# A change to a kernel

A Trainium2 kernel in raw Bass. Each change is traced through the code before it is run; then its result is given, and at the end why.

## The inputs

From the reference program:

~~~python
D_MODEL = 1024
BATCH = 1
SEQ = 1024
DEPTH = 1
D_LRU = 1024
LRU_HEADS = 16
LRU_BW = D_LRU // LRU_HEADS
RG_C = 8.0
CONV_K = 4
D_SSD = 1024
SSD_HEAD_DIM = 64
SSD_HEADS = D_SSD // SSD_HEAD_DIM
SSD_GROUPS = 4
SSD_STATE = 128
SSD_CHUNK = 128
SSD_CONV_DIM = D_SSD + 2 * SSD_GROUPS * SSD_STATE
D_MIX = D_LRU + D_SSD
IN_COLS = 2 * D_LRU + D_SSD + SSD_CONV_DIM + SSD_HEADS
MOE_GROUPS = 4
EXPERTS_PER_GROUP = 8
N_EXPERTS = MOE_GROUPS * EXPERTS_PER_GROUP
TOP_K = 2
D_EXPERT = 512
MOE_BLOCK = 128
EPS = 1e-6
kernel_name = "hybrid_rglru_ssd_hmoe_trunk"
~~~

The reference program's inputs, by name, type and shape:

~~~text
x: float32 [1, 1024, 1024]
norm_mix: float32 [1, 1024]
w_in: float32 [1, 1024, 5136]
lru_conv_w: float32 [1, 4, 1024]
lru_conv_b: float32 [1, 1024]
lru_wa: float32 [1, 16, 64, 64]
lru_ba: float32 [1, 16, 64]
lru_wx: float32 [1, 16, 64, 64]
lru_bx: float32 [1, 16, 64]
lru_lambda: float32 [1, 1024]
lru_norm: float32 [1, 1024]
ssd_conv_w: float32 [1, 4, 2048]
ssd_conv_b: float32 [1, 2048]
ssd_dt_bias: float32 [1, 16]
ssd_a_log: float32 [1, 16]
ssd_d: float32 [1, 16]
ssd_norm: float32 [1, 1024]
w_out: float32 [1, 2048, 1024]
norm_ffn: float32 [1, 1024]
w_coarse: float32 [1, 1024, 4]
b_coarse: float32 [1, 4]
w_fine: float32 [1, 4, 1024, 8]
b_fine: float32 [1, 4, 8]
w_gate: float32 [1, 32, 1024, 512]
w_up: float32 [1, 32, 1024, 512]
w_down: float32 [1, 32, 512, 1024]
final_norm: float32 [1024]
~~~

## The kernel

This version passes the check below. Parts that the changes do not touch are left out, as marked.

~~~python
from contextlib import ExitStack
import numpy as np
import concourse.bass as bass
from concourse import mybir
F32 = mybir.dt.float32
F32R = mybir.dt.float32r
I32 = mybir.dt.int32
ALU = mybir.AluOpType
ACT = mybir.ActivationFunctionType
AX_X = mybir.AxisListType.X
P = 128
D = 1024
SEQ = 1024
KT = D // P
TT = SEQ // P
NH = 16
HD = 64
NG = 4
CONV_K = 4
MG, EG = 4, 8
NE = MG * EG
DE = 512
# ... lines 23 to 32 left out
N_GR = 2 * len(TILES)
# ... lines 34 to 36 left out
NR = MG + NE
MAX_OVER = 15
NBLK = NE + MAX_OVER
NS_BLK = NE - 1
CH = KT + DE // P
KD = DE // P
HL = 6
GU_AT, DN_AT = KT - CH, KT
FINAL_AT = NS_BLK * CH + GU_AT
# ... lines 46 to 48 left out
for _n, _s in PV_SIZES.items():
    PV[_n] = sum(PV_SIZES[m] for m in list(PV_SIZES)[:list(PV_SIZES).index(_n)])
NPV = sum(PV_SIZES.values())
class Steps:
    def __init__(self, eng, sem):
        self.eng, self.sem, self.done, self.turn = eng, sem, 0, None
    def link(self, ins):
        ins.then_inc(self.sem, 1)
        self.done += 1
        self.eng.wait_ge(self.sem, self.done if self.turn is None else self.turn + self.done)
    def begin(self, i, per):
        self.turn, self.first, self.per = i * per, self.done, per
    def end(self, trips):
        assert self.done - self.first == self.per, (self.done - self.first, self.per)
        self.turn, self.done = None, self.first + trips * self.per
def link(eng, ins, sem, value):
    ins.then_inc(sem, 1)
    eng.wait_ge(sem, value)
# ... lines 67 to 69 left out
def overflow_blocks(eng, n_over, body):
    def some(lo, hi):
        with eng.Fori(lo, hi) as o:
            with eng.If(n_over > o):
                body(o)
    some(0, 3)
    with eng.If(n_over > 3):
        some(3, MAX_OVER)
def build(nc, a):
    with ExitStack() as ctx:
        def sb(name, shape, dt=F32):
            return ctx.enter_context(nc.sbuf_tensor(name, shape, dt))
        def sem(name):
            return ctx.enter_context(nc.semaphore(name))
        def dram(name, shape):
            return nc.dram_tensor(name, shape, F32).ap()
# ... lines 86 to 91 stand in the diff
        pv = sb("pv", [P, NPV])
        ident = sb("ident", [P, P])
        ones = sb("ones", [P, P])
        prep = sb("prep", [P, 4, 8])
        eps = sb("eps", [P, 2])
        stat = sb("stat", [P, 8, 16])
        cst = sb("cst", [P, 128 + 16 + 8 + 128])
        tri = sb("tri", [P, P])
        tab_i = sb("tab_i", [P, 2, NBLK], I32)
# ... lines 101 to 107 stand in the diff
            return stack.enter_context(nc.sbuf_tensor(name, shape, dt))
        XBX = hold(mixer, "XBX", [P, KT, SEQ])
        XBB = hold(mixer, "XBB", [P, KT, SEQ])
        XH = hold(mixer, "XH", [P, KT, SEQ], F32R)
        XL = hold(mixer, "XL", [P, KT, SEQ], F32R)
        T = hold(mixer, "T", [P, 8 * D])
        raw = hold(mixer, "raw", [P, RAW, GR])
# ... lines 115 to 130 left out
        xall = T[:, :].rearrange("p (t n) -> p t n", n=D)
        STATE, XW, XDT = (area(1024 * k, D) for k in range(3))
        BT, SM = area(3072, NG, P), area(3584, NG, P)
        LQ = [area(4096 + 1024 * q, KT, P) for q in range(2)]
        EAB, ACCL = area(6144, KT, P), area(7168, D)
        HRT = [area(1024 * s, D) for s in (0, 1, 3, 2, 4, 5, 6, 7)]
        area = area_of(M)
        TR, AA, TI, A2 = (area(1024 * k, D) for k in range(4))
        HRR = [area(4096 + 1024 * k, D) for k in range(2)]
# ... lines 140 to 142 left out
        H2, H2T = [area(0, D), area(1024, D)], area(2048, KT, P)
# ... lines 144 to 165 left out
        X2 = sb("X2", [P, TT, D])
        ring_dn = sb("ring_dn", [P, KD, D])
        split_b = sb("split_b", [P, 4, D], F32R)
        XB, YB, SGH = sb("XB", [P, D]), sb("YB", [P, D]), sb("SGH", [P, 2 * DE])
# ... lines 170 to 173 left out
        late = sb("late", [P, 8, D])
        XBS = [XB[:, :], late[:, 7, :]]
        ring_gu = sb("ring_gu", [P, KT, D])
# ... lines 177 to 184 left out
        nrow = stay[:, 2624:2624 + 2 * D + NR]
# ... lines 186 to 190 left out
        par_done, ones_ready, dg_ready, nm_mm = sems(
# ... lines 192 to 194 left out
        vr_ready, vt_mm, acs_mm, row_mm, sp_arg, sp_exp, dt_ready, scr_out = sems(
# ... lines 196 to 199 left out
        z_act, z_out, tap_u, u_ready, wblk_in, gt_mm, gate_act = sems(
# ... lines 201 to 216 left out
        pass_mm, last_mm, evac, x2_done, ss_mm, devo = sems(
            "pass_mm", "last_mm", "evac", "x2_done", "ss_mm", "devo")
# ... lines 219 to 223 left out
            def tile(*dims):
                n = int(np.prod(dims))
                t = region[:, at[0]:at[0] + n]
                at[0] += n
                assert at[0] <= region.shape[1]
                if len(dims) == 2:
                    return t.rearrange("p (a b) -> p a b", b=dims[1])
                if len(dims) == 3:
                    return t.rearrange("p (a b c) -> p a b c", b=dims[1], c=dims[2])
                return t
# ... lines 234 to 238 left out
        r_pos4, r_oh, r_pm = tile(MG), tile(MG), tile(4)
        r_fo, r_f, r_f2, r_pos8, r_o = tile(MG, EG), tile(EG), tile(EG), tile(EG), tile(EG)
        r_sum, r_pre = [tile(NE), tile(NE)], [tile(NE), tile(NE)]
        r_hit = tile(2, NE)
        tile = tiles_of(ring_gu[:, KT - 1, :])
        r_A = [tile(2, P), tile(2, P)]
        r_B = [tile(2, 2, NE), tile(2, 2, NE)]
        tile = tiles_of(late[:, 0:7, :].rearrange("p a n -> p (a n)"))
        r_exp, r_gw, r_w1 = tile(TT * (MG + 1)), tile(TT), tile(TT)
        r_tmp = tile(TT, 2, NE)
        r_cnt, r_nov, r_oinc, r_ost = tile(NE), tile(NE), tile(NE), tile(NE)
# ... lines 250 to 255 stand in the diff
            "rt_arg", "rt_exp", "rk_in", "rk_mm", "cnt_mm", "ab_in", "tab_used", "tab_ready")
        rank_bank = lambda t: 2 if t < TT - 1 else 0
        ov_in, ov_mm, ov_ready, xb_zero = sems("ov_in", "ov_mm", "ov_ready", "xb_zero")
        wch_in = [sem(f"wch_in{j}") for j in range(CH)]
        xb_in = [sem("xb_in0"), sem("xb_in1")]
        hi_made, lo_made, ch_used, xb_mm, xt_hi, xt_lo, sg_act, hid_ready = map(
            sem, ("hi_made", "lo_made", "ch_used", "xb_mm", "xt_hi", "xt_lo", "sg_act",
# ... lines 263 to 272 stand in the diff
        def param(name, i):
            return pv[:, PV[name] + i:PV[name] + i + 1]
        def xb(j):
            return XBX[:, j, :] if j < KT else XBB[:, j - KT, :]
        def chunk_of(c):
            return slice(c * P, (c + 1) * P)
        s3 = lambda t, n=P: t.rearrange("p (a n) -> p a n", n=n)
# ... lines 280 to 283 left out
        def _(sp):
            def x_tile(t):
                sp.dma_start(xall[:, t, :], a["x"][t]).then_inc(x_in[t], 16)
            def granule(at):
                if at < N_GR:
# ... lines 289 to 291 left out
                    source = a["win"][row]
                else:
                    source = a["wout"][at - N_GR]
                sp.dma_start(raw[:, at % RAW, :], source).then_inc(g_in[at % RAW], 16)
# ... lines 296 to 299 left out
            sp.dma_start(ident[:, :], a["ident"]).then_inc(const_in, 16)
# ... lines 301 to 319 left out
            for at in range(first_next):
                after(at)
                if at == 13:
                    sp.wait_ge(sp_exp, 5)
                    for rows, to in ((ACS, acs_d), (EA, ea_d)):
                        sp.dma_start(to.rearrange("c r l -> r c l"),
                                     rows.rearrange("r (c l) -> r c l", l=P)
                                     ).then_inc(scr_out, 16)
                if at == 20:
                    sp.wait_ge(scr_out, 32)
# ... lines 330 to 338 left out
            for i in range(KT):
# ... lines 340 to 349 left out
                if i < Z_LAST:
                    sp.wait_ge(z_act, i + 1)
                    sp.dma_start(z_d[i], TI).then_inc(z_out, 16)
# ... lines 353 to 358 left out
                if i >= Z_LAST:
                    sp.wait_ge(z_act, i + 1)
                    sp.dma_start(z_d[i], TI).then_inc(z_out, 16)
# ... lines 362 to 375 left out
            sp.wait_ge(z_out, 16 * 7)
# ... lines 377 to 388 left out
            for m in range(N_W):
# ... lines 390 to 394 left out
                for t in range(m - 2, m - 1) if 2 <= m < 7 else range(5, TT) if m == 7 else ():
                    sp.wait_ge(sqs, t + 1)
                    sp.wait_ge(ysl_done, t + 1)
                    sp.dma_start(X2[:, t, :], a["x"][t]).then_inc(x_in[t], 16)
                if m == 18:
                    sp.wait_ge(ss_mm, 2)
                    sp.wait_ge(yll_done, 8)
                    sp.dma_start(wr, a["wr"]).then_inc(late_in, 16)
                    sp.dma_start(nrow, a["nrow"].partition_broadcast(P)).then_inc(late_in, 16)
            sp.wait_ge(pass_mm, 16)
# ... lines 405 to 410 stand in the diff
            for j in range(KT, CH):
                sp.dma_start(ring[j], a["moe"][j]).then_inc(wch_in[j], 16)
            sp.wait_ge(tab_ready, 1)
            sp.wait_ge(xb_in[0], 16)
            sp.dma_start(ring[KT - 1], a["moe"][KT - 1]).then_inc(wch_in[KT - 1], 16)
            def load(j, e):
                sp.dma_start(ring[j], a["moe"][bass.ds(e * CH + j, 1)].rearrange(
                    "a p n -> p (a n)")).then_inc(wch_in[j], 16)
            for j in range(KT):
                sp.wait_ge(lo_made, j + 1)
                sp.dma_start(ring[j], a["moe"][CH + j]).then_inc(wch_in[j], 16)
            def block_loads(b, e, before):
                for j in range(KT):
                    sp.wait_ge(lo_made, b * CH + (GU_AT - CH + j + 1))
                    load(j, e)
                for j in range(KT, CH):
                    sp.wait_ge(lo_made, b * CH + (DN_AT - 2 * CH + j + 1))
# ... lines 428 to 433 stand in the diff
                before = sp.value_load(over_i[0:1, bass.ds(o, 1)], min_val=0, max_val=NE - 1)
                e = sp.value_load(over_i[0:1, bass.ds(o + 1, 1)], min_val=0, max_val=NE - 1)
                block_loads(o + NS_BLK, e, before)
            overflow_blocks(sp, n_over, overflow_block)
            before = sp.value_load(over_i[0:1, bass.ds(n_over, 1)], min_val=0, max_val=NE - 1)
            for j in range(KT):
                sp.wait_ge(lo_made, n_over * CH + (FINAL_AT - CH + j + 1))
                sp.dma_start(ring[j], a["moe"][(NE - 1) * CH + j]).then_inc(wch_in[j], 16)
            for j in range(KT, CH):
                sp.wait_ge(lo_made, n_over * CH + (FINAL_AT - KD + j - KT + 1))
                load(j, before)
# ... lines 445 to 459 stand in the diff
        def _(pe):
            def granule_mms(at, bank, halves, ks=range(KT // 2)):
                q, w = at % 2, at % SPL
                pe.wait_ge(g_lo, at + 1)
                for k in ks:
                    col = slice(k * P, (k + 1) * P)
                    kk = q * (KT // 2) + k
                    for n, (wp, x) in enumerate(((GH, XH), (GH, XL), (GL, XH))):
                        for h in halves:
                            mm = pe.matmul(ps[:, bank + h, :], wp[:, w, col],
# ... lines 470 to 476 left out
            def keep_warm(count, bank):
                for _ in range(count):
# ... lines 479 to 482 left out
            pe.wait_ge(dg_ready, 1)
# ... lines 484 to 486 left out
            mm.then_inc(nm_mm, 1)
            keep_warm(6, 5)
            for t in range(TT):
# ... lines 490 to 492 left out
                for k in range(KT):
                    mm = pe.transpose(ps[:, 2 * (t % 2) + k // 4, (k % 4) * P:(k % 4 + 1) * P],
                                      xn[t % 3][:, k * P:(k + 1) * P], ident[:, :])
# ... lines 496 to 671 left out
            def last_quarter(t, q):
                for k in (2 * q, 2 * q + 1):
                    if t == 0:
                        pe.wait_ge(g_lo, N_GR + W_ORDER.index(3 * KT + k) + 1)
# ... lines 676 to 680 left out
            def turn_x2(t, half):
                if half == 0:
                    wait(pe, x2t0, t)
                else:
                    pe.wait_ge(x2_done, t + 1)
                    wait(pe, x2t1, t)
                for k in range(4):
                    col = (4 * half + k) * P
                    mm = pe.transpose(ps[:, 4 + half, k * P:(k + 1) * P],
                                      X2[:, t, col:col + P], ident[:, :])
                mm.then_inc(tr1_mm if half else tr0_mm, 1)
# ... lines 692 to 702 left out
            def ranks(t):
# ... lines 704 to 706 left out
                else:
                    pe.wait_ge(x2_done, TT)
# ... lines 709 to 725 left out
            mm.then_inc(nm_mm, 1)
            for t in range(TT):
                if t >= 2:
                    pe.wait_ge(x2_done, t - 1)
# ... lines 730 to 733 left out
                if t >= 1:
                    if t == 1:
                        pe.wait_ge(wr_ready, 1)
# ... lines 737 to 756 left out
            def overflow_table():
                pe.wait_ge(ov_in, 1)
                for n in range(2 * TT):
                    mm = pe.matmul(ps[:, 7, 2 * NE:3 * NE], r_A2[:, n, :],
                                   r_B2[:, n, :, :].rearrange("p q e -> p (q e)"),
                                   start=(n == 0), stop=(n == 2 * TT - 1))
                mm.then_inc(ov_mm, 1)
            def turn_rows(buf, loads):
                pe.wait_ge(xb_in[buf], loads * 16)
# ... lines 766 to 768 left out
                mm.then_inc(xb_mm, 1)
            def split_product(bank, hi, lo, k, at, slot, last):
                pe.wait_ge(lo_made, at + 1)
                rows = slice(k * P, (k + 1) * P)
                for n, (x, w) in enumerate(((hi, WH), (hi, WL), (lo, WH))):
                    for h in range(2):
                        mm = pe.matmul(ps[:, bank + h, :], x[:, rows],
                                       w[slot % HL][:, h * 512:(h + 1) * 512],
                                       start=(k == 0 and n == 0), stop=(last and n == 2))
                mm.then_inc(ch_used, 1)
            def gate_up(b, at, slot, ks=range(KT)):
                pe.wait_ge(xt_lo, b + 1)
                wait(pe, hid_ready, b)
                for n, k in enumerate(ks):
                    split_product(0, XTH, XTL, k, at + n, slot + n, k == KT - 1)
            def down(b, at, slot):
                pe.wait_ge(ht_lo, b + 1)
                wait(pe, yb_act, b)
                for k in range(KD):
                    split_product(5, HTH, HTL, k, at + k, slot + k, k == KD - 1)
            def turn_hidden(b):
                pe.wait_ge(hid_ready, b + 1)
                for k in range(KD):
                    mm = pe.transpose(ps[:, 4, k * P:(k + 1) * P], HID[:, k * P:(k + 1) * P],
                                      ident[:, :])
# ... lines 794 to 797 left out
            gate_up(0, 0, 0)
            turn_rows(1, 1)
            turn_hidden(0)
            def turn(b, buf, loads):
                gate_up(b, b * CH + GU_AT, GU_AT)
                turn_rows(buf, loads)
                down(b - 1, b * CH + DN_AT - CH + KT, DN_AT - CH + KT)
# ... lines 805 to 810 stand in the diff
            turn(NS_BLK - 1, 1, NE // 2)
            n_over = pe.value_load(over_i[0:1, 17:18], min_val=0, max_val=MAX_OVER)
            def overflow_block(o):
                turn(o + NS_BLK, 1, o + (NE // 2 + 1))
            overflow_blocks(pe, n_over, overflow_block)
            last, at = n_over + NS_BLK, n_over * CH + FINAL_AT
            gate_up(last, at, GU_AT, range(KD))
            down(last - 1, at + KD, GU_AT + KD)
            gate_up(last, at + 2 * KD, GU_AT + 2 * KD, range(KD, KT))
            turn_hidden(last)
            down(last, at + 3 * KD, GU_AT + 3 * KD)
        @block.scalar
        def _(act):
            st = Steps(act, act_step)
            act.wait_ge(par_done, 1)
            act.activation(stat[:, 6, 0:1], eps[:, 0:1], ACT.Sqrt)
            def squares(t):
                act.wait_ge(x_in[t], 16)
                st.link(act.activation(junk, xall[:, t, :], ACT.Square,
                                       accum_out=stat[:, 0, t:t + 1]))
                act.activation(stat[:, 1, t:t + 1], stat[:, 0, t:t + 1], ACT.Sqrt,
                               bias=eps[:, 0:1], scale=1.0 / D).then_inc(dev_ready, 1)
            def upper(t):
                act.wait_ge(xt_ready, t + 1)
                act.activation(XH[:, :, t * P:(t + 1) * P], s3(pair(2 * (t % 2))), ACT.Copy
# ... lines 836 to 842 left out
            link(act, act.activation(VR, pair(4)[0:NH, :], ACT.Copy), vr_ready, 1)
            act.wait_ge(more_in, 32)
            st.link(act.activation(hrow[:, 1, :], hrow[:, 1, :], ACT.Exp))
            def conv_tile(j):
                act.wait_ge(g_used, AT["xbc", j] + 2)
                link(act, act.activation(xb(j), pair(2 * (j % 2)), ACT.Identity,
                                         bias=param("ssd_cb", j),
                                         scale=param("ssd_cw", 48 + j)), tap_x, j + 1)
# ... lines 851 to 864 left out
            act.activation(EA, pair(6)[0:NH, :], ACT.Exp).then_inc(sp_exp, 1)
# ... lines 866 to 868 left out
            act.wait_ge(scr_out, 32)
# ... lines 870 to 872 left out
            def z_tile(i, bank, scans):
                act.wait_ge(g_used, AT["z", i] + 2)
                wait(act, lru_done, scans)
                act.activation(TI, pair(bank), ACT.Silu).then_inc(z_act, 1)
            def square_lru(i):
                act.wait_ge(lru_g, i + 1)
                act.activation(AA, HRR[i % 2], ACT.Square).then_inc(sq_l, 1)
            def decay_exp(c):
                for q in range(2):
                    act.wait_ge(diff_ready, 2 * c + q + 1)
                    st.link(act.activation(LQ[q], LQ[q], ACT.Relu, scale=-1.0))
                    act.activation(LQ[q], LQ[q], ACT.Exp, scale=-1.0).then_inc(e_ready, 1)
            def lru_gates(i):
                one = slice(i, i + 1)
                wait(act, lru_g, i)
                for n, g in enumerate((0, 1) if i < Z_LAST else (1, 0)):
                    act.wait_ge(gt_mm, 2 * i + n + 1)
                    if g == 1:
                        act.wait_ge(z_out, 16 * (i + 1 if i < Z_LAST else i))
# ... lines 892 to 895 left out
                st.link(act.activation(AA, TR, ACT.Exp, bias=prep[:, 2, one],
                                       scale=prep[:, 2, one]))
                st.link(act.activation(TR, TR, ACT.Tanh, bias=prep[:, 3, one],
                                       scale=prep[:, 3, one]))
                link(act, act.activation(A2, AA, ACT.Square), a2_act, i + 1)
                act.wait_ge(m2_ready, i + 1)
                act.activation(A2, A2, ACT.Sqrt, bias=eps[:, 1:2]).then_inc(sq_act, 1)
                act.wait_ge(g_used, AT["g", i] + 2)
                act.activation(TR, pair(x_bank(i)), ACT.Gelu_apprx_tanh).then_inc(g_act, 1)
            def weigh_lru(p):
# ... lines 906 to 912 left out
                act.activation(YLH[:, p, :], HRT[p] if k < KT - 2 else HRR[k % 2], ACT.Copy,
                               scale=param("lru_norm", k)).then_inc(ylh_act, 1)
# ... lines 915 to 919 left out
            def lru_tap(i):
                act.wait_ge(g_used, AT["u", i] + 2)
                wait(act, hr_out, 16 * (i - 1))
                act.activation(HRR[i % 2], pair(y_bank(i)), ACT.Identity,
                               bias=param("lru_cb", i), scale=param("lru_cw", 24 + i)
# ... lines 925 to 947 left out
            def deviation(part, bank, count):
                act.wait_ge(ss_mm, count)
                act.activation(stat[:, 3, part], ps[:, bank, 0:TT], ACT.Sqrt, bias=eps[:, 0:1],
                               scale=1.0 / D).then_inc(devo, 1)
            deviation(slice(0, TT), 7, 1)
            weigh_lru(3)
            for k in range(KT):
# ... lines 955 to 959 left out
                act.activation(YSH[:, k, :], XBX[:, k, :], ACT.Copy,
                               scale=param("ssd_norm", k)).then_inc(ysh_act, 1)
# ... lines 962 to 964 left out
            def turned_x2(t, half):
                act.wait_ge(tr1_mm if half else tr0_mm, t + 1)
                wait(act, lg_mm, t)
                act.activation(H2T[:, 4 * half:4 * half + 4, :], s3(ps[:, 4 + half, :]),
                               ACT.Copy).then_inc(x2t1 if half else x2t0, 1)
            for t in range(TT):
# ... lines 971 to 973 left out
                act.wait_ge(x2_done, t + 1)
                st.link(act.activation(JUNK, X2[:, t, :], ACT.Square,
                                       accum_out=stat[:, 0, t:t + 1]))
                link(act, act.activation(stat[:, 1, t:t + 1], stat[:, 0, t:t + 1], ACT.Sqrt,
                                         bias=eps[:, 0:1], scale=1.0 / D), dev_ready,
# ... lines 979 to 981 left out
            def to_hi(j, b, at, slot):
                act.wait_ge(wch_in[j], b * 16 + 16)
                if not (isinstance(at, int) and at < HL):
                    act.wait_ge(ch_used, at + (1 - HL))
                act.activation(WH[slot % HL], ring[j], ACT.Copy).then_inc(hi_made, 1)
            def gates(b, used):
                act.wait_ge(ch_used, used)
# ... lines 989 to 991 left out
            def rows_hi(b):
                act.wait_ge(xb_mm, b + 1)
                act.activation(XTH[:, :], pair(2), ACT.Copy).then_inc(xt_hi, 1)
            def hidden_hi(b):
                act.wait_ge(hidt_mm, b + 1)
                act.activation(HTH[:, :], ps[:, 4, :], ACT.Copy).then_inc(ht_hi, 1)
            def rows_out(b, used):
                act.wait_ge(ch_used, used)
                wait(act, y_out, b * 16)
                act.activation(YB[:, :], pair(5), ACT.Copy).then_inc(yb_act, 1)
            act.wait_ge(last_mm, TT)
            for buf in range(2):
                act.activation(s3(XBS[buf]), ones[:, :].unsqueeze(1).to_broadcast([P, KT, P]),
                               ACT.Copy, scale=0.0).then_inc(xb_zero, 1)
# ... lines 1006 to 1009 left out
            act.wait_ge(rt_arg, 1)
            link(act, act.activation(r_exp, r_exp, ACT.Exp), rt_exp, 1)
# ... lines 1012 to 1017 left out
            for j in range(KT // 2):
                to_hi(j, 1, CH + GU_AT + j, GU_AT + j)
            hidden_hi(0)
            def turn(b):
                for j in range(KT // 2, KT):
                    to_hi(j, b, b * CH + (GU_AT + j), GU_AT + j)
                for j in range(KT, CH):
                    to_hi(j, b - 1, b * CH + (DN_AT - CH + j), DN_AT - CH + j)
                gates(b, b * CH + (GU_AT + KT))
                rows_hi(b + 1)
                for j in range(KT // 2):
                    to_hi(j, b + 1, b * CH + (CH + GU_AT + j), GU_AT + j)
                hidden_hi(b)
                rows_out(b - 1, b * CH + DN_AT)
            turn(1)
            with act.Fori(2, NS_BLK) as b:
                turn(b)
            n_over = act.value_load(over_i[0:1, 17:18], min_val=0, max_val=MAX_OVER)
            def overflow_block(o):
                turn(o + NS_BLK)
            overflow_blocks(act, n_over, overflow_block)
            last, at = n_over + NS_BLK, n_over * CH + FINAL_AT
            for j in range(KT, CH):
                to_hi(j, last - 1, at + (j - KD), GU_AT + j - KD)
            for j in range(KT // 2, KT):
                to_hi(j, last, at + (j + KD), GU_AT + j + KD)
            rows_out(last - 1, at + 2 * KD)
            for j in range(KT, CH):
# ... lines 1046 to 1069 stand in the diff
            link(dve, dve.tensor_tensor(
                s3(DG), ident[:, :].unsqueeze(1).to_broadcast([P, KT, P]),
                pv[:, PV["norm_mix"]:PV["norm_mix"] + KT].unsqueeze(2).to_broadcast([P, KT, P]),
                ALU.mult), dg_ready, 1)
            def lower(t):
                dve.wait_ge(xh_ready, t + 1)
                cols = slice(t * P, (t + 1) * P)
                dve.tensor_tensor(XL[:, :, cols], s3(pair(2 * (t % 2))),
                                  XH[:, :, cols].bitcast(F32), ALU.subtract
                                  ).then_inc(xl_ready, 1)
            for t in range(TT + 2):
                if t < TT:
                    dve.wait_ge(dev_ready, t + 1)
                    st.link(dve.reciprocal(stat[:, 2, t:t + 1], stat[:, 1, t:t + 1]))
                    if t == 0:
                        dve.wait_ge(nm_mm, 1)
                    if t >= 3:
                        dve.wait_ge(xt_ready, t - 2)
                    dve.scalar_tensor_tensor(xn[t % 3], xall[:, t, :], stat[:, 2, t:t + 1],
                                             pair(6), ALU.mult, ALU.mult).then_inc(xn_ready, 1)
                if t >= 2:
                    lower(t - 2)
            def softplus_tail(v, e, s, s2, p, out):
                st.link(dve.tensor_scalar(s, e, 2.0, None, ALU.add))
                st.link(dve.reciprocal(s, s))
# ... lines 1095 to 1097 left out
                for n in (13, 11, 9, 7, 5, 3):
                    st.link(dve.scalar_tensor_tensor(p, p, 1.0 / n, s2, ALU.add, ALU.mult))
                st.link(dve.scalar_tensor_tensor(p, p, 1.0, s, ALU.add, ALU.mult))
                st.link(dve.tensor_scalar(p, p, 2.0, None, ALU.mult))
                st.link(dve.scalar_tensor_tensor(out, v, 0.0, p, ALU.max, ALU.add))
# ... lines 1103 to 1177 left out
            def chunk(c):
# ... lines 1179 to 1191 left out
                for q in range(2):
                    dve.wait_ge(e_ready, 2 * c + q + 1)
                    half = LQ[q].rearrange("p (g k) l -> p g k l", g=NG)
# ... lines 1195 to 1320 left out
            for m in range(3 * TT):
# ... lines 1322 to 1332 left out
                dve.scalar_tensor_tensor(x2, ps[:, t, :], stat[:, 4, part + t:part + t + 1], x2,
                                         ALU.mult, ALU.add).then_inc(evac, 1)
            dve.wait_ge(late_in, 48)
            dve.wait_ge(nm_mm, 2)
# ... lines 1337 to 1372 left out
            link(dve, dve.tensor_tensor(r_exp[:, TT * MG:], r_m[1], r_m[0], ALU.subtract),
                 rt_arg, 1)
            def multiples(vals, op, out):
                st.link(dve.tensor_scalar(out, vals, float(P), None, op))
                for m in range(2, TT):
                    st.link(dve.scalar_tensor_tensor(out, vals, float(P * m), out, op, ALU.add))
# ... lines 1379 to 1381 left out
            def overflow_counts():
                multiples(r_cnt, ALU.is_gt, r_nov)
                st.link(dve.tensor_tensor_scan(r_oinc, ones[:, 0:NE], r_nov, 0.0, ALU.mult, ALU.add))
                st.link(dve.tensor_tensor(r_ost, r_oinc, r_nov, ALU.subtract))
                multiples(flat(r_rk), ALU.is_ge, r_J)
                st.link(dve.scalar_tensor_tensor(r_slot, r_J, -float(P), flat(r_rk), ALU.mult,
                                                 ALU.add))
                st.link(dve.tensor_tensor(r_tmp, r_M, r_ost.unsqueeze(1).unsqueeze(1).to_broadcast(
                    [P, TT, 2, NE]), ALU.mult))
                reduce(r_os, r_tmp.rearrange("p t k e -> p (t k) e"), ALU.add)
                st.link(dve.tensor_tensor(r_os, r_os, r_J, ALU.add))
                st.link(dve.tensor_scalar(r_g, r_J, 0.0, None, ALU.is_gt))
                r_is_last = r_M[:, :, :, NE - 1].rearrange("p t k -> p (t k)")
                st.link(dve.scalar_tensor_tensor(r_fin, r_is_last, r_oinc[:, NE - 1:NE],
                                                 r_is_last, ALU.mult, ALU.add))
                st.link(dve.tensor_tensor(r_blk, r_os, r_fin, ALU.subtract))
                st.link(dve.tensor_tensor(r_blk, r_blk, r_g, ALU.mult))
                st.link(dve.tensor_tensor(r_blk, r_blk, r_fin, ALU.add))
            def overflow_rows():
                n = 2 * TT
                bn = lambda t, w: t.unsqueeze(2).to_broadcast([P, n, w])
                dve.tensor_tensor(r_A2, iota.unsqueeze(1).to_broadcast([P, n, P]), bn(r_slot, P),
                                  ALU.is_equal)
                st.link(dve.tensor_tensor(r_B2[:, :, 1, :], iota[:, 1:17].unsqueeze(1)
                                          .to_broadcast([P, n, 16]), bn(r_blk, 16),
                                          ALU.is_equal))
                st.link(dve.tensor_tensor(r_B2[:, :, 0, :], r_B2[:, :, 1, :],
                                          bn(flat(r_rid), 16), ALU.mult))
# ... lines 1410 to 1423 stand in the diff
                dve.tensor_scalar(over[:, 1:17], over[:, 1:17], NE - 1.0, None, ALU.min)
                dve.memset(over[:, 0:1], NS_BLK - 1.0)
# ... lines 1426 to 1431 stand in the diff
            def to_lo(j, at, slot):
                dve.wait_ge(hi_made, at + 1)
                dve.tensor_tensor(WL[slot % HL], ring[j], WH[slot % HL].bitcast(F32),
                                  ALU.subtract).then_inc(lo_made, 1)
            def hidden(b):
                dve.wait_ge(sg_act, b + 1)
                dve.tensor_tensor(HID, SG, ps[:, 1, :], ALU.mult).then_inc(hid_ready, 1)
            def rows_lo(b):
                dve.wait_ge(xt_hi, b + 1)
                dve.tensor_tensor(XTL[:, :], pair(2), XTH[:, :].bitcast(F32),
# ... lines 1442 to 1457 left out
            for j in range(KT // 2):
                to_lo(j, CH + GU_AT + j, GU_AT + j)
            hidden_lo(0)
            def turn(b):
                for j in range(KT // 2, KT):
                    to_lo(j, b * CH + (GU_AT + j), GU_AT + j)
                for j in range(KT, CH):
                    to_lo(j, b * CH + (DN_AT - CH + j), DN_AT - CH + j)
                hidden(b)
                rows_lo(b + 1)
# ... lines 1468 to 1473 stand in the diff
                turn(b)
            n_over = dve.value_load(over_i[0:1, 17:18], min_val=0, max_val=MAX_OVER)
            def overflow_block(o):
                turn(o + NS_BLK)
            overflow_blocks(dve, n_over, overflow_block)
            last, at = n_over + NS_BLK, n_over * CH + FINAL_AT
            for j in range(KT, CH):
                to_lo(j, at + (j - KD), GU_AT + j - KD)
            for j in range(KT // 2, KT):
                to_lo(j, at + (j + KD), GU_AT + j + KD)
            for j in range(KT, CH):
# ... lines 1485 to 1491 stand in the diff
                                                   wts[:, k, t:t + 1], X2[:, t, :],
                                                   ALU.mult, ALU.add)
                    if k == 0:
# ... lines 1495 to 1509 stand in the diff
            one = ones[:, 0:1]
            def split(at):
                n = W_ORDER[at - N_GR] if at >= N_GR else None
                r = at % RAW
                hi, lo = (g[:, at % SPL, :] for g in (GH, GL))
                pool.wait_ge(g_in[r], 16 * (at // RAW + 1))
                if n is None:
                    wait(pool, g_used, at + 1 - SPL)
                elif n >= 3 * KT:
                    pool.wait_ge(pass_mm, 2 * TT)
                    hi, lo = (LW[:, q, n - 3 * KT, :] for q in range(2))
                else:
# ... lines 1522 to 1525 left out
                    elif (n - SPL) % KT == KT - 1:
# ... lines 1527 to 1530 left out
                st.link(pool.tensor_tensor(hi, raw[:, r, :], one.to_broadcast([P, GR]),
# ... lines 1532 to 1544 left out
            def add_squares(acc, part, first, ready, done, count):
                pool.wait_ge(ready, count)
# ... lines 1547 to 1578 left out
            def gather(b, buf, turned):
                wait(pool, xb_mm, turned)
                st.link(pool.tensor_copy(idx_g[:, buf:buf + 1], tab_i[:, 1, bass.ds(b, 1)]))
                pool.tensor_tensor(pad[:, 0:1], one, one, ALU.mult)
                pool.indirect_dma_start(
                    out=XBS[buf], out_offset=None, in_=h2_d,
                    in_offset=bass.IndirectOffsetOnAxis(ap=idx_g[:, buf:buf + 1], axis=0),
                    bounds_check=SEQ - 1, oob_is_err=False).then_inc(xb_in[buf], 16)
            def scatter(b):
                pool.wait_ge(yb_act, b + 1)
                wait(pool, y_out, b * 16)
                st.link(pool.tensor_copy(idx_s[:, :], tab_i[:, 0, bass.ds(b, 1)]))
                pool.tensor_tensor(pad[:, 1:2], one, one, ALU.mult)
                pool.indirect_dma_start(
                    out=y_d, out_offset=bass.IndirectOffsetOnAxis(ap=idx_s[:, 0:1], axis=0),
                    in_=YB[:, :], in_offset=None, bounds_check=2 * SEQ - 1,
                    oob_is_err=False).then_inc(y_out, 16)
# ... lines 1596 to 1600 left out
            scatter(0)
            pool.wait_ge(ov_ready, 1)
            with pool.Fori(1, NE // 2 - 2) as i:
                st.begin(i - 1, 4)
                gather(i * 2 + 3, 1, i * 2 + 2)
                scatter(i * 2 - 1)
                gather(i * 2 + 4, 0, i * 2 + 3)
                scatter(i * 2)
            st.end(NE // 2 - 3)
            gather(NS_BLK, 1, NS_BLK - 1)
            scatter(NS_BLK - 4)
            scatter(NS_BLK - 3)
            n_over = pool.value_load(over_i[0:1, 17:18], min_val=0, max_val=MAX_OVER)
            links = st.done
            def overflow_block(o):
                st.done = links
                st.begin(o, 2)
                gather(o + NE, 1, o + NE)
# ... lines 1619 to 1632 stand in the diff
    from concourse.bass_utils import run_bass_kernel_spmd
    f = {k: np.asarray(v) for k, v in inputs.items()}
    rows = lambda v: v.reshape(-1, P).T
    w_in = f["w_in"][0]
    w_dt = np.concatenate([w_in[:, DT_COL:], np.zeros((D, P - NH), np.float32)], axis=1)
    tiles = np.concatenate([w_in[:, :DT_COL], w_dt], axis=1).reshape(2, KT // 2, P, -1, P)
    tiles = tiles.transpose(3, 0, 2, 1, 4).reshape(-1, 2, P, GR)
# ... lines 1640 to 1645 left out
    for g, name in enumerate(("lru_wa", "lru_wx")):
        for q in range(2):
            s = slice(HD * q, HD * (q + 1))
            wblk[:, s, g, s] = f[name][0].reshape(KT, 2, HD, HD)[:, q]
    pv = np.concatenate([
        rows(f["norm_mix"][0]), rows(f["lru_conv_w"][0]), rows(f["lru_conv_b"][0]),
        rows(f["lru_ba"][0].reshape(-1)), rows(f["lru_bx"][0].reshape(-1)),
        rows(f["lru_lambda"][0]), rows(f["lru_norm"][0]), rows(f["ssd_norm"][0]),
        rows(f["ssd_conv_w"][0]), rows(f["ssd_conv_b"][0]),
        rows(np.repeat(f["ssd_d"][0], HD))], axis=1)
# ... lines 1656 to 1658 left out
    fine = f["w_fine"][0].transpose(1, 0, 2).reshape(D, NE)
    wr = np.concatenate([f["w_coarse"][0], fine], axis=1).reshape(KT, P, NR).transpose(1, 0, 2)
    nrow = np.concatenate([f["norm_ffn"][0], f["final_norm"], f["b_coarse"][0],
                           f["b_fine"][0].reshape(-1)])
    gu = np.stack([f["w_gate"][0].reshape(NE, KT, P, DE), f["w_up"][0].reshape(NE, KT, P, DE)],
                  axis=3).reshape(NE, KT, P, 2 * DE)
    moe = np.concatenate([gu, f["w_down"][0].reshape(NE, DE // P, P, D)], axis=1)
    n = np.arange(P, dtype=np.float32)
    tok = np.arange(TT)[None, :] * P + np.arange(P)[:, None]
    cst = np.concatenate([
        np.broadcast_to(n, (P, P)), tok + 1, SEQ + tok + 1,
        np.broadcast_to(EG - np.arange(EG), (P, EG)), n[:, None] < n[None, :]],
        axis=1).astype(np.float32)
# ... lines 1672 to 1685 left out
~~~

## The check

Each version is built for the chip and then run in the instruction-level simulator with its race detector on. The run must end, and the outputs must be finite and agree with the reference within bounds. A version can fail by a data race, a semaphore race, a deadlock, NaN or inf, wrong values, a read of memory that it has not written, or a refusal by the build. The simulator fills memory that was never written with NaN and refuses most reads of bytes that still belong to an earlier tile.

## Change 1, to the kernel above

~~~diff
--- before.py
+++ after.py
@@ -86,6 +86,7 @@
         acs_d, ea_d = dram("acs_d", [TT, NH, P]), dram("ea_d", [TT, NH, P])
         z_d, hr_d = dram("z_d", [KT, P, SEQ]), dram("hr_d", [KT, P, SEQ])
         h2_d, y_d = dram("h2_d", [SEQ, D]), dram("y_d", [2 * SEQ, D])
+        x2_d, wts_d = dram("x2_d", [SEQ, D]), dram("wts_d", [2 * SEQ, 1])
         ps = ctx.enter_context(nc.psum_tensor("ps", [P, 8, 512], F32))
         def pair(b):
             return ps[:, b:b + 2, :].rearrange("p b n -> p (b n)")
@@ -101,7 +102,8 @@
         over = sb("over", [P, 18])
         over_i = sb("over_i", [P, 18], I32)
         wts = sb("wts", [P, 2, TT])
-        pad = sb("pad", [P, 2])
+        pad = sb("pad", [P, 4])
+        row_w, tab_o, idx_f = sb("row_w", [P, 2]), sb("tab_o", [P, 16], I32), sb("idx_f", [P, 4], I32)
         idx_g, idx_s = sb("idx_g", [P, 2], I32), sb("idx_s", [P, 1], I32)
         mixer = ExitStack()
         def hold(stack, name, shape, dt=F32):
@@ -250,6 +252,7 @@
         r_J, r_slot, r_os, r_g, r_blk, r_fin = (tile(2 * TT) for _ in range(6))
         r_A2, r_B2 = tile(2 * TT, P), tile(2 * TT, 2, 16)
         r_ge = tile(16, NE)
+        r_wt, r_half = tile(P), tile(16)
         wr_ready, tr0_mm, tr1_mm, x2t0, x2t1 = sems(
             "wr_ready", "tr0_mm", "tr1_mm", "x2t0", "x2t1")
         rt_arg, rt_exp, rk_in, rk_mm, cnt_mm, ab_in, tab_used, tab_ready = sems(
@@ -263,10 +266,15 @@
                   "hid_ready"))
         hidt_mm, ht_hi, ht_lo, yb_act, y_out = map(
             sem, ("hidt_mm", "ht_hi", "ht_lo", "yb_act", "y_out"))
-        YL = [(late if t < 3 else ring_gu)[:, 2 * (t % 3):2 * (t % 3) + 2, :]
-              for t in range(TT - 2)]
-        YL += [ring_dn[:, 0:2, :], ring_dn[:, 2:4, :]]
-        FSQ = late[:, 6, :]
+        YL = [late[:, 2 * t:2 * t + 2, :] for t in range(3)]
+        YL += [ring_gu[:, 2 * t:2 * t + 2, :] for t in range(4)] + [YL[0]]
+        FSQ, ROW_X, ROW_Y = late[:, 6, :], XBS[0], XBS[1]
+        ORDER = [0, 1, TT, 2, 3, 4, 5, 6, 7]
+        BY_POOL = (0, 2, 4)
+        x2_out, x2_from = z_out, 16 * (TT - 1)
+        wts_out, wts_from = scr_out, 32
+        row_in, row_from = xb_in[0], 16 * (NE // 2)
+        wt_ready, wt_mm, wt_done, row_done = wr_ready, nm_mm, dg_ready, rt_arg
         x3_ready, dev3, inv3, scaled, o_early, o_ready, out_done = map(
             sem, ("x3_ready", "dev3", "inv3", "scaled", "o_early", "o_ready", "out_done"))
         block = ctx.enter_context(nc.Block())
@@ -405,6 +413,8 @@
             for j in range(KT - 1):
                 sp.dma_start(ring[j], a["moe"][j]).then_inc(wch_in[j], 16)
             for t in range(TT):
+                sp.wait_ge(x2_done, t + 1)
+                sp.dma_start(x2_d[P * t:P * (t + 1), :], X2[:, t, :]).then_inc(x2_out, 16)
                 sp.wait_ge(h2_ready, t + 1)
                 sp.dma_start(h2_d[P * t:P * (t + 1), :], H2[t % 2]).then_inc(h2_out[t % 2], 16)
             sp.wait_ge(last_mm, TT)
@@ -428,6 +438,9 @@
                     load(j, before)
             with sp.Fori(2, NS_BLK) as e:
                 block_loads(e, e, e - 1)
+            sp.wait_ge(wt_done, 2)
+            sp.dma_start(wts_d.rearrange("(r p) o -> r (p o)", p=P), r_wt[0:2 * TT, :]
+                         ).then_inc(wts_out, 16)
             sp.wait_ge(ov_ready, 1)
             n_over = sp.value_load(over_i[0:1, 17:18], min_val=0, max_val=MAX_OVER)
             def overflow_block(o):
@@ -445,15 +458,20 @@
             for j in range(KT, CH):
                 sp.wait_ge(lo_made, n_over * CH + (FINAL_AT + KD + j - KT + 1))
                 sp.dma_start(ring[j], a["moe"][(NE - 1) * CH + j]).then_inc(wch_in[j], 16)
-            sp.wait_ge(y_out, n_over * 16 + NE * 16)
+            sp.wait_ge(wts_out, wts_from + 16)
+            sp.wait_ge(y_out, n_over * 16 + NS_BLK * 16)
             for t in range(TT):
+                if 3 <= t < 7:
+                    sp.wait_ge(lo_made, n_over * CH + (FINAL_AT + (KD if t < 5 else KD + KT)))
+                elif t == 7:
+                    sp.wait_ge(x3_ready, 1)
                 sp.dma_start(YL[t], y_d.rearrange("(k t p) d -> t p k d", p=P, k=2)[t]
                              ).then_inc(x_in[t], 16)
             for t in range(TT):
-                if t < TT // 2:
-                    sp.wait_ge(o_early, t + 1)
+                if t in BY_POOL:
+                    sp.wait_ge(o_early, BY_POOL.index(t) + 1)
                 else:
-                    sp.wait_ge(o_ready, t - TT // 2 + 1)
+                    sp.wait_ge(o_ready, t + 1 - sum(p < t for p in BY_POOL))
                 sp.dma_start(a["out"][t], X2[:, t, :]).then_inc(out_done, 16)
             sp.wait_ge(out_done, 16 * TT)
         @block.tensor
@@ -805,6 +823,9 @@
                 turn_hidden(b)
             turn(1, 0, 2)
             overflow_table()
+            pe.wait_ge(wt_ready, 2)
+            pe.transpose(ps[0:2 * TT, 7, 0:P], wts[:, :, :].rearrange("p k t -> p (k t)"),
+                         ident[:, :]).then_inc(wt_mm, 1)
             with pe.Fori(1, NE // 2 - 1) as i:
                 turn(i * 2, 1, i + 1)
                 turn(i * 2 + 1, 0, i + 2)
@@ -1046,24 +1067,22 @@
                 to_hi(j, last, at + (j + KD), GU_AT + j + KD)
             gates(last, at + 3 * KD)
             hidden_hi(last)
-            rows_out(last, at + 4 * KD)
-            for t in range(TT):
-                act.wait_ge(x3_ready, t + 1)
-                st.link(act.activation(FSQ, X2[:, t, :], ACT.Square,
-                                       accum_out=stat[:, 4, t:t + 1]))
-                if t % 4 == 3:
-                    half = slice(t - 3, t + 1)
-                    link(act, act.activation(stat[:, 5, half], stat[:, 4, half], ACT.Sqrt,
-                                             bias=eps[:, 0:1], scale=1.0 / D), dev3, t // 4 + 1)
-                if t == 3:
-                    act.wait_ge(inv3, 1)
-                if 3 <= t < 7:
-                    act.activation(X2[:, t - 3, :], X2[:, t - 3, :], ACT.Copy,
-                                   scale=stat[:, 6, t - 3:t - 2]).then_inc(scaled, 1)
+            for n, t in enumerate(ORDER):
+                rows = X2[:, t, :] if t < TT else ROW_X
+                act.wait_ge(x3_ready, n + 1)
+                st.link(act.activation(FSQ, rows, ACT.Square, accum_out=stat[:, 4, t:t + 1]))
+                act.activation(stat[:, 5, t:t + 1], stat[:, 4, t:t + 1], ACT.Sqrt,
+                               bias=eps[:, 0:1], scale=1.0 / D).then_inc(dev3, 1)
+                p = ORDER[n - 1]
+                if n >= 1 and p in BY_POOL:
+                    act.wait_ge(inv3, BY_POOL.index(p) + 1)
+                    act.activation(X2[:, p, :], X2[:, p, :], ACT.Copy,
+                                   scale=stat[:, 6, p:p + 1]).then_inc(scaled, 1)
         @block.vector
         def _(dve):
             st = Steps(dve, dve_step)
             st.link(dve.memset(eps[:, 0:1], EPS))
+            dve.memset(row_w[:, :], 0.0)
             dve.memset(eps[:, 1:2], 1e-30).then_inc(par_done, 1)
             link(dve, dve.memset(ones[:, :], 1.0), ones_ready, 1)
             dve.wait_ge(const_in, 32)
@@ -1410,14 +1429,15 @@
                 by_token = r_B2[:, :, 1, :].rearrange("p (t k) e -> p t k e", k=2)
                 link(dve, dve.tensor_tensor(by_token, by_token, r_rid[:, :, 0:1].unsqueeze(3)
                                             .to_broadcast([P, TT, 2, 16]), ALU.mult), ov_in, 1)
-            def overflow_table():
+            def weights():
                 dve.wait_ge(rt_exp, 1)
                 reduce(r_gw, r_exp[:, 0:TT * MG].rearrange("p (t g) -> p t g", g=MG), ALU.add)
                 st.link(dve.scalar_tensor_tensor(r_w1, r_exp[:, TT * MG:], 1.0, r_gw, ALU.add,
                                                  ALU.mult))
                 st.link(dve.reciprocal(wts[:, 0, :], r_w1))
-                st.link(dve.tensor_tensor(wts[:, 1, :], wts[:, 0, :], r_exp[:, TT * MG:],
-                                          ALU.mult))
+                link(dve, dve.tensor_tensor(wts[:, 1, :], wts[:, 0, :], r_exp[:, TT * MG:],
+                                            ALU.mult), wt_ready, 2)
+            def overflow_table():
                 st.link(dve.tensor_tensor(r_ge, iota[:, 0:16].unsqueeze(2).to_broadcast(
                     [P, 16, NE]), r_oinc.unsqueeze(1).to_broadcast([P, 16, NE]), ALU.is_ge))
                 reduce(over[:, 1:17], r_ge, ALU.add)
@@ -1426,6 +1446,13 @@
                 st.link(dve.tensor_copy(over[:, 17:18], r_oinc[:, NE - 1:NE]))
                 st.link(dve.tensor_copy(over_i[:, :], over[:, :]))
                 dve.wait_ge(ov_mm, 1)
+                dve.wait_ge(wt_mm, 3)
+                own = ps[:, 7, 2 * NE:2 * NE + 16]
+                st.link(dve.tensor_scalar(r_half, own, SEQ - 8192.0, -2.0 * SEQ, ALU.is_ge,
+                                          ALU.mult))
+                st.link(dve.scalar_tensor_tensor(tab_o[:, :], own, SEQ + 8192.0, r_half, ALU.add,
+                                                 ALU.add))
+                dve.tensor_copy(r_wt[0:2 * TT, :], ps[0:2 * TT, 7, 0:P]).then_inc(wt_done, 1)
                 link(dve, dve.tensor_scalar(
                     tab_i[:, :, NS_BLK:NBLK], ps[:, 7, 2 * NE:3 * NE].rearrange(
                         "p (q e) -> p q e", q=2), 8192.0, None, ALU.add), ov_ready, 1)
@@ -1468,6 +1495,7 @@
                 for j in range(KT // 2):
                     to_lo(j, b * CH + (CH + GU_AT + j), GU_AT + j)
                 hidden_lo(b)
+            weights()
             turn(1)
             overflow_table()
             with dve.Fori(2, NS_BLK) as b:
@@ -1485,7 +1513,8 @@
                 to_lo(j, at + (j + KD), GU_AT + j + KD)
             hidden(last)
             hidden_lo(last)
-            for t in range(TT):
+            dve.wait_ge(x2_out, x2_from + 16 * TT)
+            def token_sum(t):
                 dve.wait_ge(x_in[t], 16 * 3)
                 for k in range(2):
                     ins = dve.scalar_tensor_tensor(X2[:, t, :], YL[t][:, k, :],
@@ -1495,15 +1524,32 @@
                         st.link(ins)
                     else:
                         ins.then_inc(x3_ready, 1)
-                if t == 3 or t == TT - 1:
-                    half = slice(t - 3, t + 1)
-                    dve.wait_ge(dev3, t // 4 + 1)
-                    link(dve, dve.reciprocal(stat[:, 6, half], stat[:, 5, half]), inv3,
-                         t // 4 + 1)
-            for t in range(TT // 2, TT):
-                dve.scalar_tensor_tensor(X2[:, t, :], X2[:, t, :], stat[:, 6, t:t + 1],
-                                         nrow[:, D:2 * D], ALU.mult, ALU.mult
-                                         ).then_inc(o_ready, 1)
+            def row_sum():
+                dve.wait_ge(row_in, row_from + 16 * 4)
+                st.link(dve.scalar_tensor_tensor(ROW_X, ROW_Y, row_w[:, 1:2], ROW_X, ALU.mult,
+                                                 ALU.add))
+                dve.wait_ge(ch_used, at + 4 * KD)
+                dve.scalar_tensor_tensor(ROW_X, pair(5), row_w[:, 0:1], ROW_X, ALU.mult, ALU.add
+                                         ).then_inc(x3_ready, 1)
+            def normalized(n):
+                t = ORDER[n]
+                dve.wait_ge(dev3, n + 1)
+                inverse = dve.reciprocal(stat[:, 6, t:t + 1], stat[:, 5, t:t + 1])
+                if t in BY_POOL:
+                    inverse.then_inc(inv3, 1)
+                    return
+                st.link(inverse)
+                rows, done = (X2[:, t, :], o_ready) if t < TT else (ROW_X, row_done)
+                dve.scalar_tensor_tensor(rows, rows, stat[:, 6, t:t + 1], nrow[:, D:2 * D],
+                                         ALU.mult, ALU.mult).then_inc(done, 1)
+            for n, t in enumerate(ORDER):
+                if t < TT:
+                    token_sum(t)
+                else:
+                    row_sum()
+                if n >= 1:
+                    normalized(n - 1)
+            normalized(TT)
         @block.gpsimd
         def _(pool):
             st = Steps(pool, pool_step)
@@ -1619,14 +1665,40 @@
                 scatter(o + (NS_BLK - 2))
             overflow_blocks(pool, n_over, overflow_block)
             st.turn, st.done = n_over * 2, links
-            for b in range(NS_BLK - 2, NS_BLK + 1):
-                scatter(n_over + b)
+            scatter(n_over + (NS_BLK - 2))
+            def last_rows(col, out, source, count):
+                pool.indirect_dma_start(
+                    out=out, out_offset=None, in_=source,
+                    in_offset=bass.IndirectOffsetOnAxis(ap=idx_f[:, col:col + 1], axis=0),
+                    bounds_check=count - 1, oob_is_err=False).then_inc(row_in, 16)
+            pool.wait_ge(xb_mm, NS_BLK)
+            pool.wait_ge(x2_out, x2_from + 16 * TT)
+            pool.wait_ge(wts_out, wts_from + 16)
+            pool.tensor_copy(idx_f[:, 0:1], tab_i[:, 1, bass.ds(n_over + NS_BLK, 1)])
+            pool.tensor_copy(idx_f[:, 1:2], tab_i[:, 0, bass.ds(n_over + NS_BLK, 1)])
+            st.link(pool.tensor_copy(idx_f[:, 2:3], tab_o[:, bass.ds(n_over, 1)]))
+            pool.tensor_tensor(pad[:, 2:3], one, one, ALU.mult)
+            last_rows(0, ROW_X, x2_d, SEQ)
+            last_rows(1, row_w[:, 0:1], wts_d, 2 * SEQ)
+            last_rows(2, row_w[:, 1:2], wts_d, 2 * SEQ)
+            scatter(n_over + (NS_BLK - 1))
+            pool.wait_ge(xb_mm, n_over + (NS_BLK + 1))
+            pool.wait_ge(y_out, n_over * 16 + NS_BLK * 16)
+            pool.tensor_tensor(pad[:, 3:4], one, one, ALU.mult)
+            last_rows(2, ROW_Y, y_d, 2 * SEQ)
             st.turn = None
-            for t in range(TT // 2):
-                pool.wait_ge(scaled, t + 1)
+            for n, t in enumerate(BY_POOL):
+                pool.wait_ge(scaled, n + 1)
                 pool.tensor_tensor(X2[:, t, :], X2[:, t, :], nrow[:, D:2 * D], ALU.mult
                                    ).then_inc(o_early, 1)
-            pool.wait_ge(y_out, n_over * 16 + NE * 16)
+            pool.wait_ge(row_done, 2)
+            pool.wait_ge(out_done, 16 * TT)
+            pool.indirect_dma_start(
+                out=a["out"].rearrange("t p d -> (t p) d"),
+                out_offset=bass.IndirectOffsetOnAxis(ap=idx_f[:, 0:1], axis=0),
+                in_=ROW_X, in_offset=None, bounds_check=SEQ - 1,
+                oob_is_err=False).then_inc(row_in, 16)
+            pool.wait_ge(row_in, row_from + 16 * 5)
             pool.wait_ge(scr_out, 32)
 def kernel(**inputs):
     import concourse.bacc as bacc
~~~

### Trace

1. Hunks in order.
- New DRAM `x2_d`, `wts_d`; `pad` widened; new SBUF `row_w`, `tab_o`, `idx_f`.
- Router scratch gains `r_wt`, `r_half` in `late[:, 0:7]`.
- `YL` is remapped; `ROW_X`, `ROW_Y` are new. Old semaphores reused under new names: `z_out`, `scr_out`, `xb_in[0]`, `wr_ready`, `nm_mm`, `dg_ready`, `rt_arg`.
- SP stores X2 tiles to `x2_d` and `r_wt` to `wts_d`, and its tail waits change.
- PE adds a transpose of `wts` into bank 7.
- ACT loses `rows_out(last, ...)` and has a new norm loop.
- DVE splits off `weights()`, builds `tab_o`, and has a new tail.
- Pool drops the last scatter and adds `last_rows` gathers and a final scatter into `out`.

2. Space in `late[:, 0:7]`: 40+8+8+512+128+96+2048+512+512 words, plus 128+16 new, is 4008 of 7168. `FSQ` is `late[:, 6]` and `YL[0..2]` uses rows 0 to 5, so these are disjoint. `ROW_Y` is row 7. This closes.

3. Reused counts. `xb_in[0]`: even blocks 0, 2, ..., 30 make 16 loads, 256 = `16 * (NE // 2)`; four row gathers bring 320, which `row_sum` waits for. `scr_out`: the two scratch stores make 32, and the weights store makes 48. `nm_mm` has two printed increments, so 3 is the new one. `wr_ready` has a printed wait for 1, then `link(..., wt_ready, 2)`. The `z_out` base of 112 agrees with `sp.wait_ge(z_out, 16 * 7)`, but lines around the z stores are left out, so whether 7 or 8 stores precede cannot be settled here.

4. Can PE, DVE and SP deadlock on the weights? `weights()` runs before DVE's `turn(1)` and needs only `rt_exp`; PE waits for `wt_ready` after its own `turn(1, 0, 2)`; DVE waits for `wt_mm` 3 after its `turn(1)`; SP waits for `wt_done` after its Fori. No cycle appears.

5. Ring reuse at the tail. `YL[3]`, `YL[4]` are `ring_gu` 0..3, read by the final chunks at+0..3, so `FINAL_AT + KD` covers them. `YL[5]`, `YL[6]` are 4..7, chunks at+8..11, and `KD + KT` = 12 covers those. `YL[7]` = `YL[0]` waits for `x3_ready` 1, incremented by the last op that reads `YL[0]`. The line `to_lo` signals after ACT's `hi_made`, so both readers are done.

6. Row buffers. `XB` holds block 30 last; its transpose takes `xb_mm` to 31, and Pool waits for `NS_BLK` = 31. `ROW_Y` held the last block, n_over+31, and Pool waits for n_over+32. Both closed.

7. The new transpose. Overflow table: `pe.matmul(ps[:, 7, 2 * NE:3 * NE], ...)`, and NE = 32, so columns 64..95 of bank 7 on all 128 partitions. Next on PE: `pe.transpose(ps[0:2 * TT, 7, 0:P], ...)`, so columns 0..127 on partitions 0..15. Do these overlap? Columns 64..95 of partitions 0..15 belong to both. The Trainium skill's PSUM page states that matmuls on this engine land in issue order, so the weights overwrite the table there; a start transpose does not add.

8. Could DVE read the table before the overwrite? It has `dve.wait_ge(ov_mm, 1)` followed by `dve.wait_ge(wt_mm, 3)`, and only then `own = ps[:, 7, 2 * NE:2 * NE + 16]` and the read of `ps[:, 7, 2 * NE:3 * NE]`. Every table read follows the transpose. For partitions 0..15 the table entry becomes a routing weight plus 8192.0 instead of `id - 8192` plus 8192. That index is about 8192, beyond `SEQ - 1` and `2 * SEQ - 1`, so the indirect DMAs skip it through `bounds_check`. Slots 0..15 of the final block, and of any overflow block, lose their tokens. This is certain on every schedule.

9. What do those tokens read? Pool's old loop scattered blocks n_over+30..n_over+32 exclusive, thus 29, 30 and 31 past n_over; now the last is n_over+30. Block n_over+31, the first 128 rows of expert 31, no longer reaches `y_d`. Before, each token's two rows of `y_d` were written by some block; now the rows of this block are written by no printed line. No initial fill of `y_d` is printed.

10. Who reads them? SP loads `YL[t]` from `y_d.rearrange("(k t p) d -> t p k d", ...)`, all 2*SEQ rows. The unwritten rows hold the simulator's NaN. In the code, `token_sum` multiplies and adds the loaded rows into `X2[:, t, :]`; ACT squares them, and SP stores the normalised rows to `out`.

11. Does the row path repair them? Pool's last scatter writes `ROW_X` over `out` at `idx_f[:, 0:1]`, after `out_done`, so good slots are repaired at the very end. The loads of `y_d` come before that repair. In slots 0..15, `idx_f` is out of range by step 8, so any token there is not repaired in `out`.

12. Remaining tail order: o_ready counts 1..5 for t = 1, 3, 5, 6, 7 match `t + 1 - sum(...)`; `BY_POOL` gives `o_early` 1..3; `row_done` 2 comes from `normalized(TT)`; `row_in` ends at 336. No hang found. In `own`, an empty slot gives 8192+1024-2048 = 7168, out of range as needed.

13. Weighing. Two faults meet. The unscattered final block makes the full `y_d` load read NaN, and the bank 7 overlap leaves slots 0..15 without the repair. If `y_d` started as zeros, the overlap alone would give wrong values. A report as an unwritten read is the other possible label. The forecast is NaN.

Verdict before the run: it produces NaN or inf (chance of passing: 4 in 100).

### Result

The version produced NaN or inf.

~~~text
NonfiniteError: y_d has 5120 nan elements, 1.953125%
~~~

## Trying a fix

Steps 9 and 10 found it: `5120` is five unwritten 1024-word rows, and 1.953125% makes the operand 262144 elements, one `YL[t]` load of `y_d`. A repair must write those rows finitely before the loads. Steps 7 and 8 hold too: the transpose needs free columns of bank 7.

~~~diff
--- before.py
+++ after.py
@@ -460,5 +460,5 @@
                 sp.dma_start(ring[j], a["moe"][(NE - 1) * CH + j]).then_inc(wch_in[j], 16)
             sp.wait_ge(wts_out, wts_from + 16)
-            sp.wait_ge(y_out, n_over * 16 + NS_BLK * 16)
+            sp.wait_ge(y_out, n_over * 16 + NE * 16)
             for t in range(TT):
                 if 3 <= t < 7:
@@ -825,5 +825,5 @@
             overflow_table()
             pe.wait_ge(wt_ready, 2)
-            pe.transpose(ps[0:2 * TT, 7, 0:P], wts[:, :, :].rearrange("p k t -> p (k t)"),
+            pe.transpose(ps[0:2 * TT, 7, P:2 * P], wts[:, :, :].rearrange("p k t -> p (k t)"),
                          ident[:, :]).then_inc(wt_mm, 1)
             with pe.Fori(1, NE // 2 - 1) as i:
@@ -1453,5 +1453,5 @@
                 st.link(dve.scalar_tensor_tensor(tab_o[:, :], own, SEQ + 8192.0, r_half, ALU.add,
                                                  ALU.add))
-                dve.tensor_copy(r_wt[0:2 * TT, :], ps[0:2 * TT, 7, 0:P]).then_inc(wt_done, 1)
+                dve.tensor_copy(r_wt[0:2 * TT, :], ps[0:2 * TT, 7, P:2 * P]).then_inc(wt_done, 1)
                 link(dve, dve.tensor_scalar(
                     tab_i[:, :, NS_BLK:NBLK], ps[:, 7, 2 * NE:3 * NE].rearrange(
@@ -1683,6 +1683,12 @@
             last_rows(2, row_w[:, 1:2], wts_d, 2 * SEQ)
             scatter(n_over + (NS_BLK - 1))
+            pool.wait_ge(y_out, n_over * 16 + NS_BLK * 16)
+            pool.tensor_tensor(pad[:, 0:1], one, one, ALU.mult)
+            pool.indirect_dma_start(
+                out=y_d, out_offset=bass.IndirectOffsetOnAxis(ap=idx_f[:, 1:2], axis=0),
+                in_=YB[:, :], in_offset=None, bounds_check=2 * SEQ - 1,
+                oob_is_err=False).then_inc(y_out, 16)
             pool.wait_ge(xb_mm, n_over + (NS_BLK + 1))
-            pool.wait_ge(y_out, n_over * 16 + NS_BLK * 16)
+            pool.wait_ge(y_out, n_over * 16 + NE * 16)
             pool.tensor_tensor(pad[:, 3:4], one, one, ALU.mult)
             last_rows(2, ROW_Y, y_d, 2 * SEQ)
~~~

The extra scatter puts the preceding block's finite `YB` rows at the final block's `y_d` indices. It needs no final-block product, and the row path replaces the resulting `out` rows. `y_out` reaches `16 * (n_over + NE)`, which SP and Pool now await. Columns 128 to 255 avoid the table's 64 to 95. The main risks are the `z_out` base of 112, which rests on left-out lines, and a semaphore race among the reused counts. A pass is more likely than not. Chance of passing: 66 in 100.

The patched version passed the check.

The run confirms that no NaN in `y_d` reaches the check and that the outputs agree; the patched version was not run on a chip. It does not show what the moved transpose or the extra scatter does alone. Moving the transpose cures the lost table entries. The extra scatter puts stand-in values in rows of `y_d` whose sums `ROW_X` replaces in `out`; that part only quiets the check, because the final values in `out` do not depend on them. The `YL` loads now wait for that scatter too, which follows block n_over+30's.

## Why change 1 failed

The rule comes from the check: memory never written is NaN, and a load of all of `y_d` counts every row, also one whose sum is replaced later. Before the change, Pool scattered the last block too, and SP waited for `NE` plus n_over scatters before it loaded.

The second rule is about PSUM: a start transpose replaces what it writes, so a result that is still to be read must lie outside its columns or partitions. The overlap can leave more rows of `y_d` unwritten, since overflow scatters skip the destroyed entries; how the five rows divide is not shown.

On a chip the unfilled rows alone would be replaced in `out` likewise, but the destroyed table would leave tokens unrepaired, which is harm (not run).

The trace in hindsight. Step 9 decided it, with step 10 tracing the full `y_d` load. Step 9 is wrong in "scattered blocks n_over+30..n_over+32 exclusive": `range(NS_BLK - 2, NS_BLK + 1)` gives n_over+29 to n_over+31, as its own next clause says. Step 12 is wrong in "`row_done` 2 comes from `normalized(TT)`": `ORDER[TT]` is 7, a token tile, while the row entry is `ORDER[2]`, so `normalized(2)` raises `row_done`; the count of 2 is right. Steps 7, 8 and 11 found the bank 7 overlap; the patched version moves the transpose to columns 128..255. The result settles the doubt between NaN and an unwritten-read report: NaN in `y_d`. The `z_out` base in step 3 rested on left-out lines; the patched version keeps it and the ring mapping of step 5.

To carry over. When a last block is taken out of a scatter and handled by another path, list every later read that still covers its rows. When a new matmul output goes into a PSUM bank in use, compare its columns and partitions with results not yet read.
